# A change to a kernel

A Trainium2 kernel in raw Bass. Each change is traced through the code before it is run; then its result is given, and at the end why.

## The inputs

From the reference program:

~~~python
D_MODEL = 1024
BATCH = 1
SEQ = 2048
DEPTH = 1
CHUNK = 64
EPS = 1e-6
GLA_HEADS = 4
GLA_DK = 64
GLA_DV = 128
GLA_LOWRANK = 16
GLA_GATE_NORM = 16.0
GLA_QK = GLA_HEADS * GLA_DK
GLA_V = GLA_HEADS * GLA_DV
SWA_HEADS = 8
SWA_KV_HEADS = 2
SWA_HD = 64
SWA_WINDOW = 128
SWA_WIN_CHUNKS = max(1, SWA_WINDOW // CHUNK)
SWA_Q = SWA_HEADS * SWA_HD
SWA_KV = SWA_KV_HEADS * SWA_HD
MIX_WIDTH = GLA_V + SWA_Q
IN_SPLITS = (GLA_QK, GLA_QK, GLA_V, GLA_V, GLA_LOWRANK, SWA_Q, SWA_KV, SWA_KV)
IN_WIDTH = 2 * GLA_QK + 2 * GLA_V + GLA_LOWRANK + SWA_Q + 2 * SWA_KV
N_GROUPS = 4
EXP_PER_GROUP = 8
N_EXPERTS = N_GROUPS * EXP_PER_GROUP
TOP_K = 2
D_FF_EXPERT = 512
MOE_BLOCK = 256
kernel_name = "hymba_gla_swa_sink_hmoe_block"
_drawn_inputs = setup_inputs
def setup_inputs(seed: int = 0) -> dict:
    key = jax.random.key(seed)
    ks = jax.random.split(key, 20)
    f32 = jnp.float32
    L, D = DEPTH, D_MODEL
    nrm = lambda k, shape, s: jax.random.normal(k, shape, f32) * s
    return {
        "x": jax.random.normal(ks[0], (BATCH, SEQ, D), f32),
        "norm1_w": 1.0 + nrm(ks[1], (L, D), 0.02),
        "w_in": nrm(ks[2], (L, D, IN_WIDTH), D ** -0.5),
        "b_in": nrm(ks[3], (L, IN_WIDTH), 0.01),
        "gla_w_a2": nrm(ks[4], (L, GLA_LOWRANK, GLA_QK), GLA_LOWRANK ** -0.5),
        "gla_b_a2": nrm(ks[5], (L, GLA_QK), 0.1),
        "gla_norm_w": 1.0 + nrm(ks[6], (L, GLA_DV), 0.02),
        "swa_sinks": nrm(ks[7], (L, SWA_HEADS), 0.5),
        "w_out": nrm(ks[8], (L, MIX_WIDTH, D), MIX_WIDTH ** -0.5),
        "norm2_w": 1.0 + nrm(ks[9], (L, D), 0.02),
        "w_group": nrm(ks[10], (L, D, N_GROUPS), D ** -0.5),
        "b_group": nrm(ks[11], (L, N_GROUPS), 0.01),
        "w_router": nrm(ks[12], (L, D, N_EXPERTS), D ** -0.5),
        "b_router": nrm(ks[13], (L, N_EXPERTS), 0.01),
        "w_gate": nrm(ks[14], (L, N_EXPERTS, D, D_FF_EXPERT), D ** -0.5),
        "w_up": nrm(ks[15], (L, N_EXPERTS, D, D_FF_EXPERT), D ** -0.5),
        "w_down": nrm(ks[16], (L, N_EXPERTS, D_FF_EXPERT, D), D_FF_EXPERT ** -0.5),
        "final_norm_w": 1.0 + nrm(ks[17], (D,), 0.02),
    }
def setup_inputs(seed=0):
    import zlib
    import numpy as np
    out = dict(_drawn_inputs(seed))
    spreads = {}
    factors = {'b_in': 2.802,
     'gla_norm_w': 3.571,
     'swa_sinks': 27.568,
     'b_group': 18.276,
     'b_router': 4.728,
     'final_norm_w': 8.285,
     'norm2_w': 3.578}
    for name, (base, spread) in spreads.items():
        noise = np.random.default_rng([zlib.crc32(name.encode()), seed]).standard_normal(out[name].shape)
        drawn = base * np.exp(spread * noise) if base else spread * noise
        out[name] = __import__('jax').numpy.asarray(drawn.astype(out[name].dtype))
    for name, factor in factors.items():
        out[name] = (out[name] * factor).astype(out[name].dtype)
    return out
~~~

## The kernel

This version passes the check below. Parts that the changes do not touch are left out, as marked.

~~~python
from contextlib import ExitStack
import concourse.bass as bass
import numpy as np
from concourse import mybir
F32 = mybir.dt.float32
BF16 = mybir.dt.bfloat16
I32 = mybir.dt.int32
ALU = mybir.AluOpType
ACT = mybir.ActivationFunctionType
AX = mybir.AxisListType
P = 128
SEQ, D = 2048, 1024
NT = SEQ // P
KD = D // P
CHUNK = 64
EPS = 1e-6
# ... lines 17 to 27 left out
NE = NG * EPG
NR = NG + NE
FF = 512
KF = FF // P
CAP = 256
MAIN = 160
# ... lines 34 to 39 stand in the diff
        eng.wait_ge(sem, n)
def wait_apart(eng, rider, *waits):
    waits = [(sem, n if isinstance(n, int) else eng.compute_val(n)) for sem, n in waits
             if not (isinstance(n, int) and n <= 0)]
    eng.wait_ge(*rider)
    for sem, n in waits:
        eng.wait_ge(sem, n)
CREDIT = 16
class Semaphores:
    def __init__(self, nc, ctx):
        self.made, self.nc, self.ctx = {}, nc, ctx
    def __call__(self, name):
        if name not in self.made:
            self.made[name] = self.ctx.enter_context(self.nc.semaphore(name))
# ... lines 54 to 74 left out
def mixer(nc, sem, bank, A, C, scratch, ctx):
    def sb(name, shape, dt=F32):
        return ctx.enter_context(nc.sbuf_tensor(name, shape, dt))
# ... lines 78 to 95 left out
    v2 = sb("v2_sb", [P, D])
# ... lines 97 to 115 left out
    S = sb("S", [P, 2, 2, DV])
# ... lines 117 to 129 left out
    ident, norm2, logits = C["ident"], C["norm2"], C["logits"]
    m_, nm, sums, esink, den, rden = (sm[:, n, :] for n in range(6))
    b_tm_vb = b_tm[:, C_LR:C_LR + 2 * HD + LOWRANK]
    def loads(sp):
# ... lines 134 to 137 left out
        for dst, src in first:
            sp.dma_start(dst, src).then_inc(sem("first_consts"), 16)
        for lo, hi in ((0, C_V), (C_V, C_G), (C_G, C_LR), (C_LR, IN_W)):
            for dst, src, end in ((S_KB, C_KB, IN_W), (S_LR, C_LR, C_QB), (S_QB, C_QB, C_KB)) if lo == C_LR else ((lo, lo, hi),):
                sp.dma_start(w_in[:, :, dst:dst + end - src], A["w_in"][0, :, src:end].rearrange("(k p) n -> p k n", p=P))\
                    .then_inc(sem("w_qb_loaded" if src == C_QB else f"w_in_loaded{lo}"), 16)
            if lo == C_QK:
                sp.dma_start(b_tm[:, 0:C_V], A["b_in"][0:1, 0:C_V].to_broadcast([P, C_V])).then_inc(sem("b_qk_loaded"), 16)
# ... lines 146 to 148 left out
            if lo == C_G:
                for dst, src in [(b_tm[:, C_V:C_LR], A["b_in"][0:1, C_V:C_LR].to_broadcast([P, C_LR - C_V])),
# ... lines 151 to 153 left out
                    sp.dma_start(dst, src).then_inc(sem("consts"), 16)
        for dst, src in [(sinks[:, :], A["swa_sinks"].to_broadcast([P, HB])),
# ... lines 156 to 159 left out
            sp.dma_start(dst, src).then_inc(sem("late_consts"), 16)
        sp.dma_start(w_out[:, 0:HA, :], A["w_out"][0, 0:VA, :].rearrange("(k p) n -> p k n", p=P)).then_inc(sem("w_out_loaded"), 16)
        for gg in range(2):
            rows = A["w_out"][0, VA + gg * 4 * HD:VA + (gg + 1) * 4 * HD, :]
            sp.dma_start(w_out[gg * HD:(gg + 1) * HD, HA:KD, :], rows.rearrange("(c p) n -> p c n", p=HD)).then_inc(sem("w_out_loaded"), 16)
        sp.dma_start(w_r[:, :, 0:NG], A["w_group"][0].rearrange("(k p) n -> p k n", p=P)).then_inc(sem("w_out_loaded"), 16)
# ... lines 166 to 179 stand in the diff
        return ap[t * P:(t + 1) * P, :] if isinstance(t, int) else ap[bass.ds(t * P, P), :]
    def sp_iter(sp, i, par):
        if not isinstance(i, int) or 1 <= i < NT - 1:
            wait_apart(sp, rider, (sem("xn_ready"), i + 1))
# ... lines 184 to 190 stand in the diff
        if not isinstance(i, int) or 1 <= i <= NT:
            wait_apart(sp, rider, (sem("h_ready"), 2 * i))
            sp.dma_start(tile_rows(scratch["h"], i - 1), h[:, 1 - par, :]).then_inc(sem("h_stored"), 16)
            wait_apart(sp, rider, (sem("v2_ready"), i))
            sp.dma_start(tile_rows(scratch["v2"], i - 1), v2[:, :]).then_inc(sem("v2_stored"), 16)
# ... lines 196 to 198 left out
    def bank_free(k, i):
        j, it = k, i
        for _ in range(12):
# ... lines 202 to 206 left out
            if runs(j, it):
                name, lag, taken = JOBS[j]
                return [(sem(s), (it - lag) * per + nth) for s, (per, nth) in taken.items()]
        return []
    def pe_iter(pe, i, par):
# ... lines 212 to 223 left out
        def project(name, lo, hi, col=0, stop_inc=True):
# ... lines 225 to 295 left out
        if on("g"):
            if isinstance(i, int) and i == 0:
                wait(pe, sem(f"w_in_loaded{C_G}"), 16)
            project("g", C_G, C_LR).then_inc(sem("g_done"), 1)
# ... lines 300 to 388 left out
    def act_iter(act, i, par):
# ... lines 390 to 409 left out
        if old:
            for a in range(2):
# ... lines 412 to 414 left out
                for pr in range(2):
                    hh = 2 * pr + a
                    m = act.activation(junk[:, hh * DV:(hh + 1) * DV], BK[f"og{a}"][:, pr * DV:(pr + 1) * DV], ACT.Square,
                                       accum_out=ss[:, 4 + hh:5 + hh])
# ... lines 419 to 478 left out
    def dve_iter(v_, i, par):
# ... lines 480 to 563 left out
        if old2:
            wait(v_, sem("router_done"), i - 1)
            t = i - 2
            dst = logits[:, t, :] if isinstance(t, int) else logits[:, bass.ds(t, 1), :].rearrange("p o n -> p (o n)")
            dve.tensor_tensor(dst, BK["router"][:, 0:NR], b_r[:, :], ALU.add).then_inc(sem("logits_ready"), 1)
        if new:
            wait(v_, sem("g_done"), i + 1)
            wait(v_, sem("gm_ready"), i)
            dve.tensor_tensor(g[:, :], BK["g"][:, :], b_tm[:, C_G:C_LR], ALU.add).then_inc(sem("g_ready"), 1)
        if old:
# ... lines 574 to 582 left out
            dve.tensor_tensor(mixA[:, :], mixA[:, :], gm[:, :], ALU.mult).then_inc(sem("mixA_ready"), 1)
        if new:
            wait(v_, sem("kblr_taken"), i + 1)
            wait(v_, sem("ob_done"), 2 * i)
            dve.tensor_tensor(vb[:, par, :], BK["kv"][:, P:2 * P + LOWRANK], b_tm_vb, ALU.add).then_inc(sem("vb_ready"), 1)
# ... lines 588 to 598 left out
        if old:
            wait(v_, sem("xr_loaded"), 16 * i)
            for n in range(2):
                wait(v_, sem("wo_done"), 2 * (i - 1) + n + 1)
                hs = h[:, 1 - par, n * 512:(n + 1) * 512]
                dve.tensor_tensor(hs, BK[f"wo{n}"][:, :], hs, ALU.add).then_inc(sem("h_ready"), 1)
        if new:
# ... lines 606 to 610 left out
            for n in range(4):
                wait(v_, sem("s_done"), 4 * i + n + 1)
                heads = slice(4 * (n // 2) + n % 2, 4 * (n // 2) + 4, 2)
                dve.scalar_tensor_tensor(sc[:, heads, :], BK[f"s{n}"][:, 0:2 * WK].rearrange("p (a b) -> p a b", a=2),
                                         HD ** -0.5, alibi[:, heads, :], ALU.mult, ALU.add).then_inc(sem("s_taken"), 1)
# ... lines 616 to 624 left out
            dve.tensor_scalar(nm, m_, -1.0, None, ALU.mult).then_inc(sem("nm_ready"), 1)
        if old:
# ... lines 627 to 629 left out
            dve.tensor_scalar(v2[:, :], h[:, 1 - par, :], ss[:, 9:10], None, ALU.mult).then_inc(sem("v2_ready"), 1)
    def pool_iter(po, i, par):
# ... lines 632 to 634 left out
        def rstd(ready, done, step, n_ready, n_done, src, dst, width, count, *also):
            wait_apart(po, rider, (sem(ready), n_ready), *also)
            pool.tensor_scalar(src, src, 1.0 / count, EPS, ALU.mult, ALU.add).then_inc(sem(step), 1)
            wait(po, sem(step), n_done)
            pool.tensor_tensor(dst, src, neghalf[:, 0:width], ALU.pow).then_inc(sem(done), 1)
# ... lines 640 to 651 left out
        if new:
# ... lines 653 to 656 left out
            pool.tensor_tensor(gm[:, :], g[:, :], g_t[:, :], ALU.mult).then_inc(sem("gm_step"), 1)
            po.wait_ge(sem("gm_step"), i + 1)
            pool.tensor_tensor(gm[:, :].rearrange("p (a b) -> p a b", a=HA), gm[:, :].rearrange("p (a b) -> p a b", a=HA),
                               gnorm[:, None, :].to_broadcast([P, HA, DV]), ALU.mult).then_inc(sem("gm_ready"), 1)
# ... lines 661 to 669 left out
def host_constants():
# ... lines 671 to 677 left out
    return {
# ... lines 679 to 682 left out
        "c_alibi": np.ascontiguousarray(alibi.transpose(1, 0, 2)).astype(np.float32),
        "c_neghalf": np.full((P, HA), -0.5, np.float32),
        "c_rank": (j < i).astype(np.float32) - 1.0,
# ... lines 686 to 694 stand in the diff
    def sb(name, shape, dt=F32):
        return ctx.enter_context(nc.sbuf_tensor(name, shape, dt))
    rank_c = sb("rank_c", [P, P])
    ones = sb("ones", [P, P])
    cols = sb("cols", [P, NE])
# ... lines 700 to 708 stand in the diff
    gmax, wsum, gw = sb("gmax", [P, NT]), sb("wsum", [P, NT]), sb("gw", [P, NT])
    eg, ohg, pg = sb("eg", [P, NT, NG]), sb("ohg", [P, NT, NG]), sb("pg", [P, NT, NG])
# ... lines 711 to 713 left out
    mx = sb("mx", [P, 2, NT])
# ... lines 715 to 718 left out
    novi = sb("novi", [P, NE], I32)
    one_row = sb("one_row", [P, NE])
    slot = sb("slot", [P, 2, NT])
# ... lines 722 to 728 stand in the diff
        for dst, src in ((rank_c[:, :], A["c_rank"]), (cols[:, :], A["c_cols"]),
                         (ovj[:, :], A["c_ovj"]), (tok[:, :], A["c_tok"]), (iota[:, :], A["c_iota"]),
                         (rep[:, :], A["c_rep"])):
            sp.dma_start(dst, src).then_inc(sem("route_consts"), 16)
    def act_part(act):
# ... lines 734 to 736 left out
        act.activation(mx[:, 1, :], mx[:, 1, :], ACT.Exp).then_inc(sem("route_exps"), 1)
    def flat(t):
        return t[:, :, :].rearrange("p e t -> p (e t)")
    def pe_part(pe):
        pe.wait_ge(sem("onehots_ready"), 1)
        pe.wait_ge(sem("route_consts"), 6 * 16)
        pe.matmul(bank[0][:, :], rank_c[:, :], flat(OHs), start=True, stop=False)
        pe.matmul(bank[0][:, :], ones[:, :], flat(OHcum), start=False, stop=True)
        pe.matmul(bank[1][:, 0:NE], ones[:, :], tot[:, :], start=True, stop=True).then_inc(sem("ranks_done"), 1)
# ... lines 746 to 755 stand in the diff
        steps = [0]
        def link(ins):
            steps[0] += 1
            ins.then_inc(sem("route_steps"), 1)
            v_.wait_ge(sem("route_steps"), steps[0])
        v_.wait_ge(sem("logits_ready"), NT)
        v_.wait_ge(sem("v2_stored"), 16 * NT)
        v_.wait_ge(sem("h_stored"), 16 * NT)
# ... lines 764 to 773 left out
        dve.tensor_copy(wsum[:, :], gmax[:, :]).then_inc(sem("route_args"), 1)
# ... lines 775 to 782 left out
        for n in range(2):
# ... lines 784 to 787 left out
            if n == 0:
                link(dve.scalar_tensor_tensor(el[:, :, :], oh[:, 0, :, :], -3.0e38, el[:, :, :], ALU.mult, ALU.add))
        dve.tensor_tensor(mx[:, 1, :], mx[:, 1, :], mx[:, 0, :], ALU.subtract).then_inc(sem("route_args"), 1)
# ... lines 791 to 798 stand in the diff
        link(dve.tensor_tensor(OHs[:, :, :].rearrange("p e t -> p t e"), OH[:, 0, :, :], OH[:, 1, :, :], ALU.add))
        link(dve.tensor_tensor_scan(flat(OHcum), flat(later), flat(OHs), 0.0, ALU.mult, ALU.add))
# ... lines 801 to 816 left out
        for n in range(2):
            dve.tensor_tensor(OH[:, n, :, :], OH[:, n, :, :], big[:, :, :], ALU.mult).then_inc(sem("route_steps"), 1)
# ... lines 819 to 832 left out
        row = meta_f[0:1, 0:NE]
# ... lines 834 to 836 left out
        link(dve.tensor_tensor(ovc[:, :, :], cumov[0:1, None, :].to_broadcast([1, NOV, NE]),
                               ovj[:, :].unsqueeze(2).to_broadcast([1, NOV, NE]), ALU.is_le))
        link(dve.tensor_reduce(meta_f[0:1, NE:NE + NOV], ovc[:, :, :], AX.X, ALU.add))
# ... lines 840 to 858 stand in the diff
def experts(nc, sem, bank, A, K, scratch, W, ctx):
    def sb(name, shape, dt=F32):
        return ctx.enter_context(nc.sbuf_tensor(name, shape, dt))
    xT = sb("xT", [P, KD, CAP])
# ... lines 863 to 869 stand in the diff
    meta_rider = (sem("meta_ready"), 1)
    G, U, XB, YB = bank[0:2], bank[2:4], bank[4:6], bank[6:8]
    def after(eng, pre, name, n):
        eng.wait_ge(sem(pre + name), n + CREDIT)
    def credit(eng, *names):
        for pre in ("m_", "o_"):
            for name in names:
                eng.sem_inc(sem(pre + name), CREDIT)
    def load(sp, pre, which, e):
# ... lines 879 to 895 stand in the diff
        po.indirect_dma_start(out=xt, in_=scratch["v2"].rearrange("t (q c) -> (t q) c", q=4), out_offset=None,
                              in_offset=bass.IndirectOffsetOnAxis(ap=idxc[:, 1:2], axis=0)).then_inc(sem("m_xt_loaded"), 16)
    def gather_over(po):
        for part in range(2):
            po.indirect_dma_start(out=xg[:, part, :], in_=scratch["v2"], out_offset=None,
                                  in_offset=bass.IndirectOffsetOnAxis(ap=idxc[:, part:part + 1], axis=0))\
                .then_inc(sem("o_xg_loaded"), 16)
    def copy_index(po, pre, n, col):
        wait_apart(po, meta_rider, (sem(pre + "x_done"), (3 if pre == "m_" else 4) * n + CREDIT))
        nc.gpsimd.tensor_copy(idxc[:, :], idx[:, bass.ds(col, 2)] if not isinstance(col, int) else idx[:, col:col + 2])\
            .then_inc(sem(pre + "index_ready"), 1)
        wait_apart(po, meta_rider, (sem(pre + "index_ready"), n + 1))
    def pe_x(pe, n, steps):
        for j in steps:
# ... lines 910 to 915 left out
            for c in range(4 if j < 2 else 2):
                src = xg[:, 0, (4 * j + c) * P:(4 * j + c + 1) * P] if j < 2 else xt[:, c * P:(c + 1) * P]
                m = pe.transpose(XB[j % 2][:, c * P:(c + 1) * P], src, ident)
            m.then_inc(sem("m_x_done"), 1)
    def pe_x_over(pe, n, steps):
        pre = "o_"
# ... lines 922 to 930 left out
    def pe_gate(pe, pre, n, w):
        for m_ in range(KF):
# ... lines 933 to 948 left out
            m.then_inc(sem(pre + "g_done"), 1)
    def pe_up(pe, pre, n, w):
        for m_ in range(KF):
# ... lines 952 to 958 left out
            m.then_inc(sem(pre + "u_done"), 1)
    def pe_chunk(pe, pre, n, w, next_x):
# ... lines 961 to 965 left out
        if P < w <= MAIN:
# ... lines 967 to 970 left out
            m.then_inc(sem(pre + "d_done"), 1)
        elif w > P:
# ... lines 973 to 975 left out
            m.then_inc(sem(pre + "d_done"), 1)
        for half in range(2):
# ... lines 978 to 980 left out
            m.then_inc(sem(pre + "d_done"), 2 if w == P and half == 0 else 1)
            if half == 0:
                next_x((2,))
    def act_chunk(act, pre, n):
        n_ = MAIN if pre == "m_" else CAP
        for m_ in range(KF):
# ... lines 987 to 999 stand in the diff
            after(v_, "m_", "u_done", 4 * n)
            if j < 2:
# ... lines 1002 to 1010 left out
        pre = "o_"
# ... lines 1012 to 1017 left out
    def dve_h(v_, pre, n):
        n_ = MAIN if pre == "m_" else CAP
        for m_ in range(KF):
            after(v_, pre, "sg_ready", 4 * n + m_ + 1)
            after(v_, pre, "u_done", 4 * n + m_ + 1)
            after(v_, pre, "d_done", 3 * n)
            nc.vector.tensor_tensor(hT[:, m_, 0:n_], U[m_ % 2][:, 0:n_], sg[:, m_, 0:n_], ALU.mult)\
# ... lines 1025 to 1034 stand in the diff
        kinds = {of(w) for w in WIDTHS[lo:hi]}
        if len(kinds) == 1:
            body(max(w for w in WIDTHS[lo:hi]))
            return
        mid = 1 if lo == 0 else (lo + hi) // 2
        with eng.If(cls < mid):
            among(lo, mid)
# ... lines 1042 to 1112 stand in the diff
        bank = [ctx.enter_context(nc.psum_tensor(f"bank{n}", [P, 512], F32)) for n in range(8)]
# ... lines 1114 to 1136 stand in the diff
            return eng.value_load(meta[0:1, e:e + 1] if isinstance(e, int) else meta[0:1, bass.ds(e, 1)],
                                  min_val=0, max_val=len(WIDTHS) - 1)
# ... lines 1139 to 1145 stand in the diff
                        body(j)
                eng.nop()
        @block.sync
# ... lines 1149 to 1156 stand in the diff
                mix_sp(sp, 2 * pair, 0)
                mix_sp(sp, 2 * pair + 1, 1)
            sp.wait_ge(sem("qb_done"), NT)
            load(sp, "m_", "g", 0)
# ... lines 1161 to 1199 stand in the diff
            pe.wait_ge(sem("first_consts"), 5 * 16)
            pipeline(pe, mix_pe)
            rt_pe(pe)
            pe.wait_ge(sem("meta_ready"), 1)
# ... lines 1204 to 1207 left out
            def over(j):
                pe_x_over(pe, j, range(4))
                pe_chunk(pe, "o_", j, CAP, lambda steps: None)
# ... lines 1211 to 1228 stand in the diff
            with v_.Fori(0, NE) as e:
                dve_h(v_, "m_", e)
                dve_x(v_, e + 1, range(3))
                dve_y(v_, "m_", e, 0)
            def over(j):
                dve_x_over(v_, j, range(4))
                dve_h(v_, "o_", j)
# ... lines 1236 to 1265 stand in the diff
    a = {k: np.ascontiguousarray(v) for k, v in inputs.items()}
    a["x"] = a["x"].reshape(SEQ, D)
# ... lines 1268 to 1274 left out
    A = {k: nc.dram_tensor(k + "_in", v.shape, mybir.dt.from_np(v.dtype), kind="ExternalInput").ap() for k, v in a.items()}
# ... lines 1276 to 1279 left out
~~~

## The check

Each version is built for the chip and then run in the instruction-level simulator with its race detector on. The run must end, and the outputs must be finite and agree with the reference within bounds. A version can fail by a data race, a semaphore race, a deadlock, NaN or inf, wrong values, a read of memory that it has not written, or a refusal by the build. The simulator fills memory that was never written with NaN and refuses most reads of bytes that still belong to an earlier tile.

## Change 1, to the kernel above

~~~diff
--- before.py
+++ after.py
@@ -34,6 +34,7 @@
 NOV = 25
 NSLOT = (NE + NOV) * CAP
 TAIL = 32
+SPARE = 2 * P
 WIDTHS = (P, P + TAIL // 2, MAIN)
 def wait(eng, sem, n):
     if not (isinstance(n, int) and n <= 0):
@@ -166,14 +167,11 @@
         sp.dma_start(w_r[:, :, NG:NR], A["w_router"][0].rearrange("(k p) n -> p k n", p=P)).then_inc(sem("w_out_loaded"), 16)
         sp.dma_start(b_r[:, 0:NG], A["b_group"].to_broadcast([P, NG])).then_inc(sem("w_out_loaded"), 16)
         sp.dma_start(b_r[:, NG:NR], A["b_router"].to_broadcast([P, NE])).then_inc(sem("w_out_loaded"), 16)
-    def clear_y(sp, i):
-        blocks = scratch["y"].rearrange("(b p) (r c) -> b p r c", p=P, c=128)
+    def clear_spare(sp):
+        spare = scratch["h"][SEQ:SEQ + SPARE, :].rearrange("(b p) (r c) -> b p r c", p=P, c=128)
         src = nought[:, None, :].to_broadcast([P, D // 128, 128])
-        n = NE // NT
-        for m in range(n):
-            for b in (2 * (n * i + m) + 1, 2 * NE + 2 * (n * i + m), 2 * NE + 2 * (n * i + m) + 1):
-                dst = blocks[b] if isinstance(b, int) else blocks[bass.ds(b, 1)].rearrange("o p r c -> (o p) r c")
-                sp.dma_start(dst, src).then_inc(sem("y_cleared"), 16)
+        for b in range(SPARE // P):
+            sp.dma_start(spare[b], src).then_inc(sem("spare_cleared"), 16)
     FIRST, CONSTS, LATE, W_OUT = 5 * 16, 5 * 16, 6 * 16, 7 * 16
     rider = (sem("first_consts"), FIRST)
     def tile_rows(ap, t):
@@ -184,7 +182,8 @@
             nxt = i + 1 if isinstance(i, int) else (i + 1) & (NT - 1)
             sp.dma_start(x[:, :], tile_rows(A["x"], nxt)).then_inc(sem("x_loaded"), 16)
         if not isinstance(i, int) or i < NT:
-            clear_y(sp, i)
+            if isinstance(i, int) and i == 1:
+                clear_spare(sp)
             wait_apart(sp, rider, (sem("h_stored"), 16 * (i - 1)),
                        (sem("v2_ready"), i - 1))
             sp.dma_start(h[:, par, :], tile_rows(A["x"], i)).then_inc(sem("xr_loaded"), 16)
@@ -686,9 +685,10 @@
         "c_tie": np.tile(np.arange(EPG, 0, -1, dtype=np.float32), (P, 1)),
         "c_cols": np.tile(np.arange(NE, dtype=np.float32) * CAP, (P, 1)),
         "c_ovj": np.arange(NOV, dtype=np.float32)[None, :],
-        "c_tok": (np.arange(NT)[None, :] * P + np.arange(P)[:, None]).astype(np.float32),
+        "c_tok": (1 + np.arange(NT)[None, :] * P + np.arange(P)[:, None]).astype(np.float32),
         "c_rep": np.concatenate([np.tile(np.eye(P, TAIL, dtype=np.float32), (1, P // TAIL)),
-                                 np.arange(P, dtype=np.float32)[:, None] // TAIL], 1),
+                                 np.arange(P, dtype=np.float32)[:, None] // TAIL,
+                                 (SEQ + 1 + np.arange(2) * P + np.arange(P)[:, None])], 1).astype(np.float32),
         "c_iota": np.tile(np.arange(P, dtype=np.float32), (P, 1)),
     }
 def routing(nc, sem, bank, A, K, scratch, ctx):
@@ -700,9 +700,13 @@
     ovj = sb("ovj", [1, NOV])
     tok = sb("tok", [P, NT])
     iota = sb("iota", [P, P])
-    rep = sb("rep", [P, P + 1])
+    rep = sb("rep", [P, P + 3])
+    NCOL = NSLOT // P
+    column_t = sb("column_t", [P, 2 * NT, NCOL])
     idx_f = sb("idx_f", [P, NE])
-    NCOL = NSLOT // P
+    empty = sb("empty", [P, NCOL])
+    put_f = sb("put_f", [P, NCOL])
+    spread = sb("spread", [P, 2, NE])
     place = sb("place", [P, 2 * NT, P])
     column = sb("column", [P, 2 * NT, NCOL])
     lof, hif = sb("slot_lo_f", [P, 2 * NT]), sb("slot_hi_f", [P, 2 * NT])
@@ -722,7 +726,7 @@
     lo, hi = (sb(n, [P, 2, NT], I32) for n in ("slot_lo", "slot_hi"))
     ovc, meta_f = sb("ovc", [1, NOV, NE]), sb("meta_f", [1, NE + NOV + 1])
     logits, gates, dest, idx, meta = K["logits"], K["gates"], K["dest"], K["idx"], K["meta"]
-    tie = K["tie"]
+    tie, put, weight = K["tie"], K["put"], K["weight"]
     def sp_loads(sp):
         wait(sp, sem("logits_ready"), NT)
         sp.wait_ge(sem("v2_stored"), 16 * NT)
@@ -746,10 +750,18 @@
         for g in range(2 * NT):
             if g % PART == 0:
                 pe.wait_ge(sem("columns_ready"), g // PART + 1)
-            m = pe.matmul(bank[2][:, 0:NCOL], place[:, g, :], column[:, g, :], start=g == 0, stop=g == 2 * NT - 1)
-        m.then_inc(sem("slots_done"), 1)
-        pe.wait_ge(sem("idx_tail_ready"), 1)
-        pe.matmul(bank[3][:, 0:NE], rep[:, 0:P], idx_f[:, :], start=True, stop=True).then_inc(sem("idx_spread"), 1)
+            m = pe.matmul(bank[2][:, 0:NCOL], place[:, g, :], column_t[:, g, :], start=g == 0, stop=g == 2 * NT - 1)
+        m.then_inc(sem("slot_sums"), 1)
+        pe.wait_ge(sem("spread_args"), 1)
+        pe.matmul(bank[3][:, 0:NE], rep[:, 0:P], idx_f[:, :], start=True, stop=True).then_inc(sem("slot_sums"), 1)
+        for g in range(2 * NT):
+            if g % PART == 0:
+                pe.wait_ge(sem("columns_ready"), (2 * NT + g) // PART + 1)
+            m = pe.matmul(bank[4][:, 0:NCOL], place[:, g, :], column[:, g, :], start=g == 0, stop=g == 2 * NT - 1)
+        m.then_inc(sem("slot_sums"), 1)
+        pe.wait_ge(sem("spread_args"), 2)
+        pe.matmul(bank[5][:, 0:2 * NE], rep[:, 0:P], spread[:, :, :].rearrange("p a b -> p (a b)"), start=True, stop=True)\
+            .then_inc(sem("slot_sums"), 1)
     PART = 8
     def dve_part(v_):
         dve = nc.vector
@@ -791,8 +803,8 @@
         v_.wait_ge(sem("route_exps"), 2)
         link(dve.tensor_scalar(gmax[:, :], mx[:, 1, :], 1.0, None, ALU.add))
         link(dve.reciprocal(gmax[:, :], gmax[:, :]))
-        link(dve.tensor_tensor(gates[:, :, 0], gw[:, :], gmax[:, :], ALU.mult))
-        link(dve.tensor_tensor(gates[:, :, 1], gates[:, :, 0], mx[:, 1, :], ALU.mult))
+        link(dve.tensor_tensor(gates[:, 0, :], gw[:, :], gmax[:, :], ALU.mult))
+        link(dve.tensor_tensor(gates[:, 1, :], gates[:, 0, :], mx[:, 1, :], ALU.mult))
         for n in range(2):
             link(dve.tensor_tensor(OH[:, n, :, :].rearrange("p t (g e) -> p t g e", g=NG), ohg_b,
                                    oh[:, n, :, :].unsqueeze(2).to_broadcast([P, NT, NG, EPG]), ALU.mult))
@@ -840,19 +852,40 @@
         link(dve.tensor_scalar(meta_f[0:1, NE:NE + NOV], meta_f[0:1, NE:NE + NOV], float(NE - 1), None, ALU.min))
         link(dve.tensor_copy(meta_f[0:1, NE + NOV:NE + NOV + 1], cumov[0:1, NE - 1:NE]))
         dve.tensor_copy(meta[0:1, 0:NE + NOV + 1], meta_f[0:1, :]).then_inc(sem("meta_ready"), 1)
-        v_.wait_ge(sem("slots_done"), 1)
-        dve.tensor_copy(idx[:, 0:NCOL:2], bank[2][:, 0:NCOL:2]).then_inc(sem("idx_ready"), 1)
-        dve.tensor_copy(idx_f[:, :], bank[2][:, 1:2 * NE:2]).then_inc(sem("idx_tail_ready"), 1)
-        dve.tensor_copy(idx[:, 2 * NE + 1:NCOL:2], bank[2][:, 2 * NE + 1:NCOL:2])
-        v_.wait_ge(sem("idx_spread"), 1)
+        v_.wait_ge(sem("slot_sums"), 1)
+        found = bank[2][:, 0:NCOL]
+        dve.tensor_scalar(idx[:, 0:NCOL:2], found[:, 0:NCOL:2], -1.0, 0.0, ALU.add, ALU.max).then_inc(sem("idx_ready"), 1)
+        dve.tensor_scalar(idx_f[:, :], found[:, 1:2 * NE:2], -1.0, 0.0, ALU.add, ALU.max).then_inc(sem("spread_args"), 1)
+        dve.tensor_scalar(idx[:, 2 * NE + 1:NCOL:2], found[:, 2 * NE + 1:NCOL:2], -1.0, 0.0, ALU.add, ALU.max)
+        v_.wait_ge(sem("slot_sums"), 2)
         dve.tensor_scalar(idx[:, 1:2 * NE:2], bank[3][:, 0:NE], 4.0, rep[:, P:P + 1], ALU.mult, ALU.add)\
             .then_inc(sem("idx_ready"), 1)
+        pairs = lambda t: t.rearrange("p (n b) -> p n b", b=2)
+        link(dve.scalar_tensor_tensor(pairs(empty[:, :]), pairs(found), 0.0,
+                                      rep[:, None, P + 1:P + 3].to_broadcast([P, NCOL // 2, 2]), ALU.is_equal, ALU.mult))
+        link(dve.scalar_tensor_tensor(put_f[:, :], found, -1.0, empty[:, :], ALU.add, ALU.add))
+        dve.tensor_copy(put[:, 0:NCOL:2], put_f[:, 0:NCOL:2])
+        dve.tensor_copy(put[:, 2 * NE + 1:NCOL:2], put_f[:, 2 * NE + 1:NCOL:2])
+        dve.tensor_copy(spread[:, 0, :], put_f[:, 1:2 * NE:2])
+        v_.wait_ge(sem("slot_sums"), 3)
+        dve.tensor_copy(spread[:, 1, :], bank[4][:, 1:2 * NE:2]).then_inc(sem("spread_args"), 1)
+        dve.tensor_copy(weight[:, 0:NCOL:2], bank[4][:, 0:NCOL:2])
+        dve.tensor_copy(weight[:, 2 * NE + 1:NCOL:2], bank[4][:, 2 * NE + 1:NCOL:2])
+        v_.wait_ge(sem("slot_sums"), 4)
+        dve.tensor_scalar(put[:, 1:2 * NE:2], bank[5][:, 0:NE], 4.0, rep[:, P:P + 1], ALU.mult, ALU.add).then_inc(sem("puts_ready"), 1)
+        dve.tensor_copy(weight[:, 1:2 * NE:2], bank[5][:, NE:2 * NE]).then_inc(sem("puts_ready"), 1)
     def pool_part(po):
         for n, g in enumerate(range(0, 2 * NT, PART)):
             po.wait_ge(sem("onehots_made"), n + 1)
             t = g % NT
+            nc.gpsimd.tensor_tensor(column_t[:, g:g + PART, :], column[:, g:g + PART, :],
+                                    tok[:, t:t + PART].unsqueeze(2).to_broadcast([P, PART, NCOL]), ALU.mult)\
+                .then_inc(sem("columns_ready"), 1)
+        flat_gates = gates[:, :, :].rearrange("p n t -> p (n t)")
+        for n, g in enumerate(range(0, 2 * NT, PART)):
+            po.wait_ge(sem("columns_ready"), 2 * NT // PART + n)
             nc.gpsimd.tensor_tensor(column[:, g:g + PART, :], column[:, g:g + PART, :],
-                                    tok[:, t:t + PART].unsqueeze(2).to_broadcast([P, PART, NCOL]), ALU.mult)\
+                                    flat_gates[:, g:g + PART].unsqueeze(2).to_broadcast([P, PART, NCOL]), ALU.mult)\
                 .then_inc(sem("columns_ready"), 1)
         po.wait_ge(sem("idx_ready"), 2)
     return sp_loads, pe_part, act_part, dve_part, pool_part
@@ -863,7 +896,9 @@
     sg = sb("sg", [P, KF, CAP])
     hT = sb("hT", [P, KF, CAP])
     y = sb("y", [P, 2, D])
-    idxc = sb("idxc", [P, 2], I32)
+    idxc, putc = sb("idxc", [P, 2], I32), sb("putc", [P, 2], I32)
+    gatec = sb("gatec", [P, 2])
+    put, weight = K["put"], K["weight"]
     ident, norm2, meta, idx, xg = K["ident"], K["norm2"], K["meta"], K["idx"], K["xg"]
     wg, wu, wd = W
     xt, yt = xg[:, 1, 0:CAP], y[:, 1, 0:CAP]
@@ -879,17 +914,24 @@
         dst, name = {"g": (wg, "w_gate"), "u": (wu, "w_up"), "d": (wd, "w_down")}[which]
         src = A[name][0, e:e + 1] if isinstance(e, int) else A[name][0, bass.ds(e, 1)]
         sp.dma_start(dst, src.rearrange("e (k p) n -> p (e k) n", p=P)).then_inc(sem(f"{pre}{name}_loaded"), 16)
-    def rows_of(row, n):
-        return scratch["y"][row:row + n, :] if isinstance(row, int) else scratch["y"][bass.ds(row, n), :]
-    def store(sp, e):
-        stored = sem("m_y_stored")
-        sp.dma_start(rows_of(e * CAP, P), y[:, 0, :]).then_inc(stored, 16)
-        for j in range(4):
-            sp.dma_start(rows_of(e * CAP + P, TAIL)[:, j * CAP:(j + 1) * CAP], yt[j * TAIL:(j + 1) * TAIL, :]).then_inc(stored, 16)
-    def store_over(sp, j):
-        for part in range(2):
-            sp.dma_start(rows_of((NE + j) * CAP + part * P, P), y[:, part, :]).then_inc(sem("o_y_stored"), 16)
-        sp.sem_inc(sem("o_y_stored"), 48)
+    def put_back(po, pre, src, col, quarters=False):
+        table = scratch["h"].rearrange("t (q c) -> (t q) c", q=4) if quarters else scratch["h"]
+        po.indirect_dma_start(out=table, out_offset=bass.IndirectOffsetOnAxis(ap=putc[:, col:col + 1], axis=0),
+                              in_=src, in_offset=None, compute_op=ALU.add).then_inc(sem(pre + "y_put"), 16)
+    def scatter(po, pre, n, col):
+        after(po, pre, "yA_taken", 2 * n + 2)
+        after(po, pre, "yD_taken", n + 1 if pre == "m_" else 2 * n + 2)
+        nc.gpsimd.tensor_copy(putc[:, :], put[:, bass.ds(col, 2)] if not isinstance(col, int) else put[:, col:col + 2])\
+            .then_inc(sem(pre + "put_index_ready"), 1)
+        wait_apart(po, meta_rider, (sem(pre + "put_index_ready"), n + 1))
+        put_back(po, pre, y[:, 0, :], 0)
+        if pre == "m_":
+            put_back(po, pre, yt, 1, quarters=True)
+        else:
+            put_back(po, pre, y[:, 1, :], 1)
+    def scattered(po, pre, n):
+        wait_apart(po, meta_rider, (sem(pre + "y_put"), 32 * n))
+        po.sem_inc(sem(pre + "y_free"), 1)
     def gather(po):
         po.indirect_dma_start(out=xg[:, 0, :], in_=scratch["v2"], out_offset=None,
                               in_offset=bass.IndirectOffsetOnAxis(ap=idxc[:, 0:1], axis=0)).then_inc(sem("m_xg_loaded"), 16)
@@ -987,13 +1029,18 @@
             after(act, pre, "g_done", 4 * n + m_ + 1)
             after(act, pre, "h_ready", 4 * (n - 1) + m_ + 1)
             act.activation(sg[:, m_, 0:n_], G[m_ % 2][:, 0:n_], ACT.Silu).then_inc(sem(pre + "sg_ready"), 1)
-        wait(act, sem(f"{pre}y_stored"), 80 * (n + 1))
+        after(act, pre, "yD_taken", n if pre == "m_" else 2 * n)
+        col = 2 * n if pre == "m_" else 2 * NE + 2 * n
+        act.activation(gatec[:, :], weight[:, bass.ds(col, 2)], ACT.Copy).then_inc(sem(pre + "gate_ready"), 1)
+        after(act, pre, "gate_ready", n + 1)
+        after(act, pre, "y_free", n)
         for part in (1, 0):
             after(act, pre, "d_done", 3 * n + 2 - part)
             if part and pre == "m_":
-                act.activation(yt, G[0][:, 0:CAP], ACT.Copy).then_inc(sem("m_yA_taken"), 1)
+                act.activation(yt, G[0][:, 0:CAP], ACT.Copy, scale=gatec[:, 1:2]).then_inc(sem("m_yA_taken"), 1)
             else:
-                act.activation(y[:, part, 0:512], (YB, G)[part][0][:, :], ACT.Copy).then_inc(sem(pre + "yA_taken"), 1)
+                act.activation(y[:, part, 0:512], (YB, G)[part][0][:, :], ACT.Copy, scale=gatec[:, part:part + 1])\
+                    .then_inc(sem(pre + "yA_taken"), 1)
     def dve_x(v_, n, steps):
         for j in steps:
             after(v_, "m_", "x_done", 3 * n + j + 1)
@@ -1025,10 +1072,12 @@
                 .then_inc(sem(pre + "h_ready"), 1)
     def dve_y(v_, pre, n, part):
         if part or pre == "m_":
-            wait(v_, sem(f"{pre}y_stored"), 80 * (n + 1))
+            after(v_, pre, "gate_ready", n + 1)
+            after(v_, pre, "y_free", n)
         after(v_, pre, "d_done", 3 * n + 3 - 2 * part)
-        nc.vector.tensor_copy(y[:, part, 512:D], (YB, G)[part][1][:, :]).then_inc(sem(pre + "yD_taken"), 1)
-    return (credit, load, store, store_over, gather, gather_over, copy_index, pe_x, pe_x_over, pe_chunk, act_chunk,
+        nc.vector.tensor_scalar(y[:, part, 512:D], (YB, G)[part][1][:, :], gatec[:, part:part + 1], None, ALU.mult)\
+            .then_inc(sem(pre + "yD_taken"), 1)
+    return (credit, load, scatter, scattered, gather, gather_over, copy_index, pe_x, pe_x_over, pe_chunk, act_chunk,
             dve_x, dve_x_over, dve_h, dve_y)
 def by_width(eng, cls, body, of=lambda w: w):
     def among(lo, hi):
@@ -1042,71 +1091,48 @@
         with eng.Else():
             among(mid, hi)
     among(0, len(WIDTHS))
-NYG = 4
-def combine(nc, sem, A, K, scratch, W, ctx):
+def finish(nc, sem, A, scratch, W, ctx):
     def sb(name, shape, dt=F32):
         return ctx.enter_context(nc.sbuf_tensor(name, shape, dt))
-    hc = sb("hc", [P, NT, D])
-    yg = W[:, 0:2 * NYG * D].rearrange("p (b n d) -> p b n d", b=NYG, n=2)
-    oc = sb("oc", [P, 2, D])
+    PIECES = ((0, 1), (1, 4), (4, 12), (12, 16))
+    h_rest = sb("h_rest", [P, 4, D])
+    hc = [W[:, t * D:(t + 1) * D] for t in range(NT - 4)] + [h_rest[:, t, :] for t in range(4)]
     fw = sb("fw", [P, D])
     fjunk = sb("fjunk", [P, 2, D], BF16)
     fs = sb("fs", [P, NT, 2])
     fk = sb("fk", [P, 2])
-    gates, dest = K["gates"], K["dest"]
-    TPQ = NT // 4
+    def dve_first(v_):
+        nc.vector.memset(fk[:, 0:1], EPS).then_inc(sem("puts_ready"), 1)
+        nc.vector.memset(fk[:, 1:2], -0.5).then_inc(sem("puts_ready"), 1)
     def sp_first(sp):
         sp.dma_start(fw[:, :], A["final_norm_w"].rearrange("(o n) -> o n", o=1).to_broadcast([P, D])).then_inc(sem("fw_loaded"), 16)
-    def sp_h(sp):
-        for n in range(NT // TPQ):
-            t0 = n * TPQ
-            sp.dma_start(hc[:, t0:t0 + TPQ, :], scratch["h"][t0 * P:(t0 + TPQ) * P, :].rearrange("(t p) d -> p t d", p=P))\
-                .then_inc(sem("h_back"), 16)
     def sp_tiles(sp):
+        for n, (lo, hi) in enumerate(PIECES):
+            dst = W[:, lo * D:hi * D].rearrange("p (t d) -> p t d", d=D) if lo < NT - 4 else h_rest[:, :, :]
+            sp.dma_start(dst, scratch["h"][lo * P:hi * P, :].rearrange("(t p) d -> p t d", p=P)).then_inc(sem(f"h_back{n}"), 16)
         for t in range(NT):
             sp.wait_ge(sem("sum_o_ready"), t + 1)
-            sp.dma_start(A["out"][t * P:(t + 1) * P, :], oc[:, t % 2, :]).then_inc(sem(f"out_stored{t % 2}"), 16)
+            sp.dma_start(A["out"][t * P:(t + 1) * P, :], hc[t]).then_inc(sem("out_stored"), 16)
     def pool_tiles(po):
-        def fetch(t):
-            b = t % NYG
-            wait(po, sem("sum_s_ready"), t - NYG + 1)
-            for n in range(2):
-                po.indirect_dma_start(out=yg[:, b, n, :], in_=scratch["y"], out_offset=None,
-                                      in_offset=bass.IndirectOffsetOnAxis(ap=dest[:, n * NT + t:n * NT + t + 1], axis=0))\
-                    .then_inc(sem(f"yg_loaded{b}"), 16)
-        for t in range(NYG - 1):
-            fetch(t)
         for t in range(NT):
-            if t + NYG - 1 < NT:
-                fetch(t + NYG - 1)
             po.wait_ge(sem("fmean_ready"), t + 1)
             nc.gpsimd.tensor_tensor(fs[:, t, 1:2], fs[:, t, 0:1], fk[:, 1:2], ALU.pow).then_inc(sem("froot_ready"), 1)
     def act_tiles(act):
-        act.wait_ge(sem("fk_ready"), 2)
         for t in range(NT):
-            wait(act, sem("sum_s_ready"), t + 1)
-            act.activation(fjunk[:, t % 2, :], hc[:, t, :], ACT.Square, scale=D ** -0.5, accum_out=fs[:, t, 0:1])\
+            for n, (lo, _) in enumerate(PIECES):
+                if lo == t:
+                    act.wait_ge(sem(f"h_back{n}"), 16)
+            act.activation(fjunk[:, t % 2, :], hc[t], ACT.Square, scale=D ** -0.5, accum_out=fs[:, t, 0:1])\
                 .then_inc(sem("fss_ready"), 1)
             act.wait_ge(sem("fss_ready"), t + 1)
             act.activation(fs[:, t, 0:1], fs[:, t, 0:1], ACT.Identity, bias=fk[:, 0:1]).then_inc(sem("fmean_ready"), 1)
     def dve_tiles(v_):
-        def add(t):
-            b, ht = t % NYG, hc[:, t, :]
-            v_.wait_ge(sem(f"yg_loaded{b}"), 32 * (t // NYG + 1))
-            nc.vector.scalar_tensor_tensor(ht, yg[:, b, 0, :], gates[:, t, 0:1], ht, ALU.mult, ALU.add).then_inc(sem("sum_steps"), 1)
-            v_.wait_ge(sem("sum_steps"), t + 1)
-            nc.vector.scalar_tensor_tensor(ht, yg[:, b, 1, :], gates[:, t, 1:2], ht, ALU.mult, ALU.add).then_inc(sem("sum_s_ready"), 1)
-        nc.vector.memset(fk[:, 0:1], EPS).then_inc(sem("fk_ready"), 1)
-        nc.vector.memset(fk[:, 1:2], -0.5).then_inc(sem("fk_ready"), 1)
-        add(0)
+        v_.wait_ge(sem("fw_loaded"), 16)
         for t in range(NT):
-            if t + 1 < NT:
-                add(t + 1)
             v_.wait_ge(sem("froot_ready"), t + 1)
-            wait(v_, sem(f"out_stored{t % 2}"), 16 * (t // 2))
-            nc.vector.scalar_tensor_tensor(oc[:, t % 2, :], hc[:, t, :], fs[:, t, 1:2], fw[:, :], ALU.mult, ALU.mult)\
+            nc.vector.scalar_tensor_tensor(hc[t], hc[t], fs[:, t, 1:2], fw[:, :], ALU.mult, ALU.mult)\
                 .then_inc(sem("sum_o_ready"), 1)
-    return sp_first, sp_h, sp_tiles, pool_tiles, act_tiles, dve_tiles
+    return sp_first, dve_first, sp_tiles, pool_tiles, act_tiles, dve_tiles
 def program(nc, A):
     with ExitStack() as ctx:
         sem = Semaphores(nc, ctx)
@@ -1114,23 +1140,23 @@
         def sb(name, shape, dt=F32):
             return ctx.enter_context(nc.sbuf_tensor(name, shape, dt))
         ident, norm2, logits = sb("ident", [P, P]), sb("norm2_sb", [P, KD]), sb("logits", [P, NT, NR])
-        gates, dest = sb("gates", [P, NT, 2]), sb("dest", [P, 2 * NT], I32)
+        gates, dest = sb("gates", [P, 2, NT]), sb("dest", [P, 2 * NT], I32)
         tie = sb("tie", [P, EPG])
         idx, meta = sb("idx", [P, NSLOT // P], I32), sb("meta", [1, 64], I32)
-        K = {"ident": ident[:, :], "norm2": norm2[:, :], "logits": logits, "tie": tie, "gates": gates, "dest": dest[:, :],
+        put, weight = sb("put", [P, NSLOT // P], I32), sb("weight", [P, NSLOT // P])
+        K = {"put": put, "weight": weight, "ident": ident[:, :], "norm2": norm2[:, :], "logits": logits, "tie": tie, "gates": gates, "dest": dest[:, :],
              "idx": idx[:, :], "meta": meta}
-        scratch = {"h": nc.dram_tensor("h_dram", (SEQ, D), F32).ap(), "v2": nc.dram_tensor("v2_dram", (SEQ, D), F32).ap(),
-                   "y": nc.dram_tensor("y_dram", (2 * NE * CAP, D), F32).ap()}
+        scratch = {"h": nc.dram_tensor("h_dram", (SEQ + SPARE, D), F32).ap(), "v2": nc.dram_tensor("v2_dram", (SEQ, D), F32).ap()}
         with ExitStack() as mem:
             mix_sp_loads, mix_sp, mix_pe, mix_act, mix_dve, mix_pool = mixer(nc, sem, bank, A, K, scratch, mem)
         wts = ctx.enter_context(nc.sbuf_tensor("wts", [P, 3 * KD * FF], F32))
         weights = [wts[:, n * KD * FF:(n + 1) * KD * FF].rearrange("p (k n) -> p k n", k=k) for n, k in enumerate((KD, KD, KF))]
-        cb_sp_first, cb_sp_h, cb_sp, cb_pool, cb_act, cb_dve = combine(nc, sem, A, K, scratch, wts, ctx)
+        fin_sp_first, fin_dve_first, fin_sp, fin_pool, fin_act, fin_dve = finish(nc, sem, A, scratch, wts, ctx)
         K["xg"] = sb("xg", [P, 2, D])
         with ExitStack() as mem:
             rt_sp_loads, rt_pe, rt_act, rt_dve, rt_pool = routing(nc, sem, bank, A, K, scratch, mem)
         with ExitStack() as mem:
-            (credit, load, store, store_over, gather, gather_over, copy_index, pe_x, pe_x_over, pe_chunk, act_chunk,
+            (credit, load, scatter, scattered, gather, gather_over, copy_index, pe_x, pe_x_over, pe_chunk, act_chunk,
              dve_x, dve_x_over, dve_h, dve_y) = experts(nc, sem, bank, A, K, scratch, weights, mem)
         block = ctx.enter_context(nc.Block())
         def chunk_class(eng, e):
@@ -1139,7 +1165,7 @@
         def overflow(eng, body):
             n_over = eng.value_load(meta[0:1, NE + NOV:NE + NOV + 1], min_val=0, max_val=NOV)
             with eng.If(n_over > 0):
-                eng.wait_ge(sem("m_y_stored"), 80 * NE + 80)
+                eng.wait_ge(sem("m_y_free"), NE + CREDIT)
                 eng.nop()
                 with eng.Fori(0, NOV) as j:
                     with eng.If(j < n_over):
@@ -1149,8 +1175,6 @@
         def _(sp):
             sp.wait_ge(sem("filled"), 1)
             mix_sp_loads(sp)
-            for pre in ("m_", "o_"):
-                sp.sem_inc(sem(f"{pre}y_stored"), 80)
             mix_sp(sp, 0, 0)
             mix_sp(sp, 1, 1)
             with sp.Fori(1, NT // 2) as pair:
@@ -1161,39 +1185,27 @@
             mix_sp(sp, NT, 0)
             mix_sp(sp, NT + 1, 1)
             rt_sp_loads(sp)
-            cb_sp_first(sp)
+            fin_sp_first(sp)
             sp.wait_ge(sem("wo_done"), 2 * NT)
             load(sp, "m_", "u", 0)
             load(sp, "m_", "d", 0)
-            sp.wait_ge(sem("h_stored"), 16 * NT)
-            cb_sp_h(sp)
             sp.wait_ge(sem("meta_ready"), 1)
-            sp.wait_ge(sem("y_cleared"), 16 * NE * 3)
             def expert(e):
-                if not isinstance(e, int):
-                    for which, done in (("g", "g_done"), ("u", "u_done"), ("d", "d_done")):
-                        per = 3 if which == "d" else 4
-                        wait_apart(sp, (sem("meta_ready"), 1), (sem("m_" + done), per * e + per + CREDIT))
-                        load(sp, "m_", which, e + 1)
-                wait_apart(sp, (sem("meta_ready"), 1), (sem("m_yA_taken"), 2 * e + 2 + CREDIT), (sem("m_yD_taken"), e + 1 + CREDIT))
-                store(sp, e)
+                for which, done in (("g", "g_done"), ("u", "u_done"), ("d", "d_done")):
+                    per = 3 if which == "d" else 4
+                    wait_apart(sp, (sem("meta_ready"), 1), (sem("m_" + done), per * e + per + CREDIT))
+                    load(sp, "m_", which, e + 1)
             with sp.Fori(0, NE - 1) as e:
                 expert(e)
-            expert(NE - 1)
             def over(j):
                 e = sp.value_load(meta[0:1, bass.ds(NE + j, 1)], min_val=0, max_val=NE - 1)
                 wait_apart(sp, (sem("meta_ready"), 1), (sem("o_d_done"), 3 * j + CREDIT))
                 for which in "gud":
                     load(sp, "o_", which, e)
-                wait_apart(sp, (sem("meta_ready"), 1), (sem("o_yA_taken"), 2 * j + 2 + CREDIT), (sem("o_yD_taken"), 2 * j + 2 + CREDIT))
-                store_over(sp, j)
             overflow(sp, over)
-            sp.wait_ge(sem("h_back"), 4 * 16)
-            sp.wait_ge(sem("m_y_stored"), 80 * NE + 80)
-            sp.sem_inc(sem("h_there"), 1)
-            cb_sp(sp)
-            for q in range(2):
-                sp.wait_ge(sem(f"out_stored{q}"), 16 * (NT // 2))
+            sp.wait_ge(sem("h_summed"), 1)
+            fin_sp(sp)
+            sp.wait_ge(sem("out_stored"), 16 * NT)
         @block.tensor
         def _(pe):
             credit(pe, "x_done", "g_done", "u_done", "d_done")
@@ -1211,18 +1223,20 @@
             overflow(pe, over)
         @block.scalar
         def _(act):
-            credit(act, "sg_ready", "yA_taken")
+            credit(act, "sg_ready", "yA_taken", "gate_ready")
             pipeline(act, mix_act)
             rt_act(act)
             act.wait_ge(sem("meta_ready"), 1)
+            act.wait_ge(sem("puts_ready"), 4)
             with act.Fori(0, NE) as e:
                 act_chunk(act, "m_", e)
             overflow(act, lambda j: act_chunk(act, "o_", j))
-            cb_act(act)
+            fin_act(act)
         @block.vector
         def _(v_):
             credit(v_, "xT_ready", "h_ready", "yD_taken")
             pipeline(v_, mix_dve)
+            fin_dve_first(v_)
             rt_dve(v_)
             v_.wait_ge(sem("meta_ready"), 1)
             dve_x(v_, 0, range(3))
@@ -1236,30 +1250,39 @@
                 dve_y(v_, "o_", j, 1)
                 dve_y(v_, "o_", j, 0)
             overflow(v_, over)
-            v_.wait_ge(sem("fw_loaded"), 16)
-            v_.wait_ge(sem("h_there"), 1)
-            cb_dve(v_)
+            fin_dve(v_)
         @block.gpsimd
         def _(po):
             pipeline(po, mix_pool)
             rt_pool(po)
             po.wait_ge(sem("meta_ready"), 1)
-            with po.Fori(0, NE) as e:
+            po.sem_inc(sem("m_y_free"), CREDIT)
+            po.sem_inc(sem("o_y_free"), CREDIT)
+            for e in range(2):
                 copy_index(po, "m_", e, 2 * e)
                 gather(po)
-            copy_index(po, "m_", NE, 0)
-            gather(po)
+            po.wait_ge(sem("h_stored"), 16 * NT)
+            po.wait_ge(sem("spare_cleared"), 16 * SPARE // P)
+            po.wait_ge(sem("puts_ready"), 4)
+            scatter(po, "m_", 0, 0)
+            with po.Fori(1, NE) as e:
+                copy_index(po, "m_", e + 1, 2 * e + 2)
+                gather(po)
+                scattered(po, "m_", e)
+                scatter(po, "m_", e, 2 * e)
+            scattered(po, "m_", NE)
             def over(j):
                 copy_index(po, "o_", j, 2 * (NE + j))
                 gather_over(po)
-                wait_apart(po, (sem("meta_ready"), 1), (sem("o_y_stored"), 80 * j + 160))
+                scatter(po, "o_", j, 2 * (NE + j))
+                wait_apart(po, (sem("meta_ready"), 1), (sem("o_y_put"), 32 * j + 32))
+                po.sem_inc(sem("o_y_free"), 1)
                 po.nop()
             overflow(po, over)
-            po.wait_ge(sem("m_y_stored"), 80 * NE + 80)
             po.wait_ge(sem("m_x_done"), 3 * NE + 3 + CREDIT)
             po.wait_ge(sem("m_xT_ready"), 3 * NE + 3 + CREDIT)
-            po.wait_ge(sem("h_there"), 1)
-            cb_pool(po)
+            po.sem_inc(sem("h_summed"), 1)
+            fin_pool(po)
 def kernel(**inputs):
     import concourse.bacc as bacc
     from concourse.bass_utils import run_bass_kernel_spmd
~~~

### Trace

1. Hunks in order.
 - Constants: `SPARE = 256` is new.
 - Mixer SP: `clear_y` becomes `clear_spare`, two DMAs into rows SEQ..SEQ+255 of `h`, semaphore `spare_cleared`, issued at i == 1.
 - Host constants: `c_tok` is shifted by 1; `c_rep` gains two columns.
 - Routing buffers: `rep` [P,131], `column_t`, `empty`, `put_f`, `spread`; `put` and `weight` come from K.
 - Routing PE: banks 2, 3, 4 and 5, semaphores `slot_sums` and `spread_args`.
 - Routing DVE: gates become [P,2,NT]; new index arithmetic, `puts_ready`.
 - Routing Pool: a second pass scales `column` by the gates.
 - Experts: accumulating scatters into `h`, `putc`, `gatec`, semaphores `y_put`, `y_free`, `gate_ready`, `put_index_ready`.
 - `combine` becomes `finish`, with `hc` in `wts` plus `h_rest`.
 - Program: allocation, waits and queues follow.

2. Spare rows and indices. An empty slot has sum 0, so `put_f` = -1 + (SEQ+1+128b+p) = SEQ+128b+p, at most 2303, inside 2304 rows. A filled slot holds token+1, giving the token. For the tail, `rep[:, 0:P]` copies row m%32, then `*4 + p//32`; the maximum is below 4*2304. Gather indices use max(sum-1, 0). Gates for empty slots are 0. Values close, and the spare rows are zeroed before Pool's `spare_cleared` wait at 32.

3. Do accumulates collide? Within one expert a token has one slot, and the empty slots of the two parts name different spare rows. Between chunks, `scattered(po, "m_", e)` waits `y_put >= 32*e`, the total of all issued DMAs, before `scatter(e)`. The Trainium skill's DMA page warns that an accumulate beside another access of the same bytes loses data; here the full count is awaited. Overflow chunk j waits `32*j+32`. The store of `h` is complete through `h_stored >= 16*NT`. Closed.

4. Credits and liveness. `m_y_free` starts at 16 from Pool. ACT chunk 0 needs 16. Chunk 1 needs 17, supplied by `scattered(1)` in trip e=1, after `copy_index(2)`, which needs `x_done` 6+16. Chunk 1's transposes run ahead of its own chunk (`next_x((2,))` inside chunk 0), and gather 1 is issued before scatter 0. In a middle trip e=16, `scattered(16)` needs scatter 15, already issued. The last trip e=31 copies columns 64 and 65, inside 114. Then `scattered(NE)` brings the count to 32+16, which `overflow` awaits. No cycle in the printed waits.

5. `gatec` and `putc`. ACT rewrites `gatec` after `yD_taken` for the previous chunk. DVE waits `gate_ready` n+1. `putc` is rewritten only after `scattered`. For the overflow, `yD_taken` 2n matches two increments per chunk. Closed.

6. `fk` is written by `fin_dve_first` straight after the mixer pipeline, before the `v2_stored` and `h_stored` waits. `fk` shares space released by the mixer. Does it lie on `v2` or `h`, which SP may still be storing? Its offset after `wts` is 49152+16384+4096+4096+128 = 73856 bytes from the released base. `w_in` alone takes 8*2320*4 = 74240 bytes, but the order of the mixer's first allocations is left out. If it lies in weights, DVE's `wait(v_, sem("router_done"), i - 1)` at i = NT+1 covers PE's reads. Undecided, not relied on.

7. Routing's PE order. `column_t` needs `columns_ready` 1..4; the second pass needs 5..8, where Pool waits `2 * NT // PART + n` = 4+n before overwriting `column`, so all four first products are finished. PE's reads of `column` wait for counts 5..8. `slot_sums` 1..4 come from PE in program order. `spread_args` 2 is raised by the DVE instruction after `spread[:, 0, :]` in its FIFO. Closed.

8. Banks 4 and 5. In `experts`, `G, U, XB, YB = bank[0:2], bank[2:4], bank[4:6], bank[6:8]`, so XB is exactly banks 4 and 5. The old routing lines shown read banks 2 and 3 at this point, and U's first writes follow the transposed x from DVE. Now DVE also reads:
 - `dve.tensor_copy(weight[:, 0:NCOL:2], bank[4][:, 0:NCOL:2])` and the odd overflow columns, both after the `spread_args` increment to 2;
 - `bank[5][:, 0:NE]` and `bank[5][:, NE:2 * NE]`, after `slot_sums` 4.
 PE's next work is `pe.transpose(XB[j % 2]...)` for chunk 0: j=0 into bank 4, j=1 into bank 5. Does anything hold it until those reads end?

9. Candidate orderings for step 8.
 - PE's bank 5 matmul waits `spread_args` 2, which precedes both `weight` reads of bank 4.
 - `meta_ready` was raised before `slot_sums` 1 was awaited on DVE, so it is earlier still.
 - The gather of chunk 0 follows Pool's `idx_ready` 2; DVE raised that before the `pairs` arithmetic, so earlier again.
 - `puts_ready` is raised after the reads (its last two increments are on the bank 5 reads), but its waiters are ACT, before its expert loop, and Pool, after `gather` for e = 0 and e = 1. Neither precedes the first transposes.
 - `xT_ready` cannot do it: DVE adds CREDIT at its start, and the first real increments come from `dve_x`, which itself waits `x_done` of the same step. A wait of PE's j=0 above the credit would never end.
 Lines 910 to 915 and 1204 to 1207 are left out. They are unchanged, so they cannot wait on the new `puts_ready`, and no other semaphore printed is raised after these reads and before DVE's own wait on `x_done`.

10. Can it bite in time? Pool needs an index copy and a gather of about 2 µs after `idx_ready`, while DVE has a handful of small operations beside its waits for `slot_sums` 3 and 4, so the reads may finish first in practice. That is timing only; no semaphore states it. The PSUM page says TensorE writing a bank × quadrant that VectorE reads raises `PSUM_COLLISION`, and the race detector looks for this unordered pair.

11. Remaining places. `finish` overwrites `wts` only after `h_summed`, which follows the last `y_put` and so every down projection. ACT waits each `h_back{n}`; DVE's in-place product follows `fmean` and `froot`; the output store follows `sum_o_ready`. `fk` is covered by `puts_ready` 4 on ACT and Pool. Each VectorE instruction reads at most one PSUM tensor. Net space falls for the finish buffers; the mixer phase grows by 912 bytes of `put` and `weight`, and its total cannot be formed.

12. Weighing. Values and liveness close. The firm finding is step 8: chunk 0's transposes into banks 4 and 5 have no order behind DVE's last routing reads of the same banks. The `fk` question is secondary. The forecast is a data race on PSUM, with doubt left by the omitted lines and by the favourable timing.

Verdict before the run: it fails with a data race (chance of passing: 30 in 100).

### Result

The version failed with a data race.

~~~text
RaceCondition: Single-core race (core 0)
WRITE(idxc) without proper synchronization with prior op READ(place) which is PE instruction #2901, but this WRITE is only synchronized with PE instructions through #2888.
Prior Instruction I-1462 :  PE Matmult out=[dt.float32@bank4_set:[[512, 128], [1, 114]]] in=[dt.float32@column_set+1368:[[3648, 128], [1, 114]], dt.float32@place_set+1536:[[4096, 128], [1, 128]]] start_tensor_calc=False stop_tensor_calc=False tile_size=(128, 128) tile_position=(0, 0) 
Current Instruction I-3671 :  PL TensorCopy wait:S[m_x_done]>=16 out=[dt.int32@idxc_set:[[2, 128], [1, 2]]] in=[dt.int32@idx_set:[[114, 128], [1, 2]]]  update:S[m_index_ready]++1
~~~

## Trying a fix

Pool's first `copy_index` (I-3671, `m_x_done` at least 16, so n = 0) writes `idxc` where the released routing tensor `place` still lies. PE #2901 (I-1462) reads `place` at 1536 and `column` at 1368: g = 12 of the new bank 4 pass. Counting 13 matmuls back gives #2888, the bank 3 product, which Pool knows through `slot_sums` 2 and `idx_ready` 2. The change added two products behind that point but left Pool's `puts_ready` wait after both copies. Pool has to wait for `puts_ready` 4 before its first copy, since DVE raises it after `slot_sums` 4. ACT already waits there, and DVE awaited `slot_sums` 4 itself. The PSUM pair of step 8 is the same slip on PE, whose transposes reuse banks 4 and 5, so PE takes the wait too.

~~~diff
--- before.py
+++ after.py
@@ -1213,4 +1213,5 @@
             pipeline(pe, mix_pe)
             rt_pe(pe)
+            pe.wait_ge(sem("puts_ready"), 4)
             pe.wait_ge(sem("meta_ready"), 1)
             pe_x(pe, 0, range(3))
@@ -1259,4 +1260,5 @@
             po.sem_inc(sem("m_y_free"), CREDIT)
             po.sem_inc(sem("o_y_free"), CREDIT)
+            po.wait_ge(sem("puts_ready"), 4)
             for e in range(2):
                 copy_index(po, "m_", e, 2 * e)
@@ -1264,5 +1266,4 @@
             po.wait_ge(sem("h_stored"), 16 * NT)
             po.wait_ge(sem("spare_cleared"), 16 * SPARE // P)
-            po.wait_ge(sem("puts_ready"), 4)
             scatter(po, "m_", 0, 0)
             with po.Fori(1, NE) as e:
~~~

Both waits stand behind every routing product and DVE's last reads of banks 4 and 5. The count of 4 is two `fk` memsets plus the two final reads of bank 5, none of which needs a later Pool or PE step, so no cycle arises, and no space is added. What remains is a fault that this one hid: the two accumulating scatters of one chunk are in flight together on `h`, and a detector that ignores their row indices could refuse them. Chance of passing: 77 in 100.

The patched version passed the check.

The run confirms the Pool wait: the reported pair is gone. The forecast fault behind it did not appear: the race detector accepts the two scatters of a chunk. Neither was run on a chip. It is a cure. Its price is that chunk 0's index copy and gather can no longer overlap the second pass. Chunk 1's already followed it, because its copy waits for `m_x_done` 3+16, which PE raises only after the routing products. The PE wait was not tested alone. Calling the PSUM pair "the same slip" guessed at left-out lines: if chunk 0's transposes wait for their gather, the moved Pool wait orders them already.

## Why change 1 failed

The deciding rule comes from the message and the code: a write onto reused bytes must be ordered after their last reader has completed. `routing` and `experts` allocate in successive `with ExitStack() as mem:` scopes. Before the change the only pass over `place` ended at `slots_done`, ahead of both `idx_ready` increments. The Trainium skill's overview calls unsynchronised access to the same memory a real hazard: on a chip, index bits could reach the second pass as one-hots. No run on a chip shows that harm.

The trace in hindsight. The outcome was forecast from a wrong cause: steps 8 to 10 and 12 blame banks 4 and 5. Step 9 held the decisive fact, that `idx_ready` 2 comes before the `pairs` arithmetic, but no step asked which routing bytes `idxc` occupies; step 5 treated only the reuse of `gatec` and `putc` from chunk to chunk.

Steps 8 and 9 rest on left-out lines 910 to 915 and 1204 to 1207. The failing run does not confirm that bank race, and the patched version, which orders both pairs at once, does not show whether it existed.

Step 6 was left open. The failure does not settle it, though the patched version passes in the simulator with `fk` written at the same place.

To carry over. When a change adds a later read of a scratch buffer whose scope is then released and reused, find the first write of every buffer in the next scope that can share its bytes, and check that this write is ordered behind the new last read, not only the old one.
